# A change to a kernel

A Trainium2 kernel in Tile for eight cores. Each change is traced through the code before it is run; then its result is given, and at the end why.

## The inputs

From the reference program:

~~~python
D_MODEL = 1024
BATCH = 1
SEQ = 2048
DEPTH = 1
CHUNK = 64
SUB_CHUNK = 16
N_SUB = CHUNK // SUB_CHUNK
N_MEM = 256
M_HEADS = 4
M_DK = 128
M_DV = 128
M_QK = M_HEADS * M_DK
M_WIDTH = M_HEADS * M_DV
CONV_W = 4
G_HEADS = 4
G_DK = 64
G_DV = 128
G_QK = G_HEADS * G_DK
G_WIDTH = G_HEADS * G_DV
G_RANK = 16
G_TAU = 16.0
MIX_WIDTH = M_WIDTH + G_WIDTH
X_HEADS = 4
X_DH = D_MODEL // X_HEADS
D_FF = 4 * D_MODEL
ALPHA = (2.0 * DEPTH) ** 0.25
BETA = (8.0 * DEPTH) ** -0.25
LN_EPS = 1e-5
IN_SIZES = (M_QK, M_QK, M_WIDTH, M_WIDTH, M_HEADS, M_HEADS, G_QK, G_QK, G_WIDTH, G_WIDTH, G_RANK)
IN_COLS = sum(IN_SIZES)
IN_SPLITS = tuple(int(s) for s in np.cumsum(IN_SIZES)[:-1])
kernel_name = "hymba_mlstm_gla_deepnorm_memxattn"
_first_inputs = setup_float32
_narrow_inputs = setup_float32
~~~

## The kernel

This version passes the check below. Parts that the changes do not touch are left out, as marked.

~~~python
import math
import ml_dtypes
import numpy as np
import concourse.bass as bass
from concourse import mybir
BF = mybir.dt.bfloat16
F32 = mybir.dt.float32
AF = mybir.ActivationFunctionType
OP = mybir.AluOpType
AX = mybir.AxisListType
ALL8 = ("core_a", "core_b", "hbm")
ALPHA = 2.0 ** 0.25
EPS = 1e-5
LEVELS = (64, 32, 16, 8, 4, 2, 1)
FINE = (16, 8, 4, 2, 1, 0)
C_LV = 0
C_PREF = 7 * 128
C_SUF = 8 * 128
C_ONE = 9 * 128
C_ID = 10 * 128
C_CM = 11 * 128
C_SEL = 12 * 128
C_MSK = 16 * 128
C_END = 16 * 128 + 6 * 32
R_HALO = 0
R_NEG = 1
R_BET = 10
R_END = 10 + 72
def input_shard_spec():
    return {
        "x_wk": (None, None, ALL8),
        "x_wv": (None, None, ALL8),
    }
def const_table():
    u = np.arange(128)[:, None]
    t = np.arange(128)[None, :]
# ... lines 37 to 51 left out
    tt = np.arange(32)[None, :]
# ... lines 53 to 58 left out
    return tab.astype(ml_dtypes.bfloat16)
def rank_table():
    tab = np.zeros((8, R_END), np.float32)
    for r in range(8):
        tab[r, R_HALO] = 1.0 if r > 0 else 0.0
        for q in range(8):
            tab[r, R_NEG + q] = 0.0 if q < r else -1e30
            for j in range(8):
                tab[r, R_BET + q * 8 + j] = 1.0 if q < j < r else 0.0
        for j in range(8):
            tab[r, R_BET + 64 + j] = 1.0 if j < r else 0.0
    return tab
def kernel(tc, ins, outs):
    nc = tc.nc
    out = outs[0]
    V, S, G, T = nc.vector, nc.scalar, nc.gpsimd, nc.tensor
    ctab = nc.inline_tensor(const_table(), name="ctab")
    rtab = nc.inline_tensor(rank_table(), name="rtab")
    eye32 = nc.inline_tensor(np.eye(128, dtype=np.float32), name="eye32")
    PS = bass.MemoryType.PSUM
    pid = nc.sync.partition_id()
    groups = [list(range(8))]
    with tc.tile_pool(name="keep", bufs=1) as kp, tc.tile_pool(
        name="wts", bufs=8
    ) as wp, tc.tile_pool(name="ln", bufs=2) as lp, tc.tile_pool(
        name="ps", bufs=8, space=PS
    ) as pp:
        def bank(dtype=F32):
            return pp.tile([128, 512 if dtype == F32 else 1024], dtype, tag="b", name="bk")
        def wtile(src, shape="p a c"):
            t = wp.tile([128, 8, 512], BF, tag="w", name="w")
            nc.sync.dma_start(out=t[:], in_=src.rearrange("(a p) c -> p a c", p=128))
            return t
        def wtile2(src):
            t = wp.tile([128, 4, 1024], BF, tag="w", name="w2")
            nc.sync.dma_start(out=t[:], in_=src.rearrange("(a p) c -> p a c", p=128))
            return t
        cb = kp.tile([128, C_END], BF, name="cb")
        rt = kp.tile([128, R_END], F32, name="rt")
        idf = kp.tile([128, 128], F32, name="idf")
        vT = kp.tile([128, 88], F32, name="vT")
        eps = kp.tile([128, 2], F32, name="eps")
        hT = kp.tile([128, 8, 260], BF, name="hT")
        h1T = kp.tile([128, 8, 256], BF, name="h1T")
        kvall = kp.tile([128, 8, 512], BF, name="kvall")
        scall = kp.tile([128, 8, 10], F32, name="scall")
        ident = cb[:, C_ID : C_ID + 128]
        V.memset(eps[:, 0:1], EPS)
        V.memset(eps[:, 1:2], EPS / (ALPHA * ALPHA))
        def ln_stats(halves, n, epscol):
            st = lp.tile([128, 2, 6], F32, tag="st", name="st")
            for i, hv in enumerate(halves):
                V.bn_stats(st[:n, i, :], hv)
            mv = lp.tile([128, 2], F32, tag="mv", name="mv")
            V.bn_aggr(mv[:n], st[:n].rearrange("p a b -> p (a b)"))
            rs = lp.tile([128, 2], F32, tag="rs", name="rs")
            S.activation(rs[:n, 0:1], mv[:n, 1:2], AF.Ln, bias=eps[:n, epscol : epscol + 1])
            S.activation(rs[:n, 0:1], rs[:n, 0:1], AF.Exp, scale=-0.5)
            V.scalar_tensor_tensor(rs[:n, 1:2], mv[:n, 0:1], -1.0, rs[:n, 0:1], OP.mult, OP.mult)
            return mv, rs
        def ln_to_T(halves, epscol, dst, off, gcol, tt):
            mv, rs = ln_stats(halves, 128, epscol)
            xh = lp.tile([128, 1024], BF, tag="xh", name="xh")
            V.tensor_scalar(xh[:, 0:512], halves[0], mv[:, 0:1], rs[:, 0:1], OP.subtract, OP.mult)
            S.activation(xh[:, 512:1024], halves[1], AF.Identity, bias=rs[:, 1:2], scale=rs[:, 0:1])
            pt = bank(BF)
            for k in range(8):
                T.transpose(pt[:, k * 128 : (k + 1) * 128], xh[:, k * 128 : (k + 1) * 128], ident)
            for k in range(8):
                d = dst[:, k, off + tt * 128 : off + tt * 128 + 128]
                i = pt[:, k * 128 : (k + 1) * 128]
                if k % 2 == 0:
                    V.tensor_scalar(d, i, vT[:, gcol + k : gcol + k + 1], vT[:, gcol + 8 + k : gcol + 9 + k], OP.mult, OP.add)
                else:
                    S.activation(d, i, AF.Identity, bias=vT[:, gcol + 8 + k : gcol + 9 + k], scale=vT[:, gcol + k : gcol + k + 1])
        with tc.tile_pool(name="mix", bufs=1) as mp:
            def share(tag, shape, name, dt=BF):
                return mp.tile(shape, dt, tag=tag, name=name)
            stall = mp.tile([128, 8, 772], BF, name="stall")
            xm = share("xm", [128, 4, 1024], "xm")
            x = xm[:, 0:2]
            mem = xm[:, 2:4]
            xh3 = share("t1", [128, 1024], "xh3")
            xin = ins["x"][0].rearrange("(a p) d -> p a d", p=128)
            xr = ins["x"][0].rearrange("(c r) d -> c r d", c=8)
            S.dma_start(out=mem, in_=ins["mem"][0].rearrange("(a p) d -> p a d", p=128))
            S.dma_start(out=cb[:], in_=ctab[:, :])
            wk = share("t2", [128, 8, 128], "wk")
            wv = share("t3", [128, 8, 128], "wv")
            S.dma_start(out=wk[:], in_=ins["x_wk"][0].rearrange("(a p) c -> p a c", p=128))
            S.dma_start(out=wv[:], in_=ins["x_wv"][0].rearrange("(a p) c -> p a c", p=128))
            nc.sync.dma_start(out=x, in_=xin[:, bass.ds(pid * 2, 2), :])
            nc.sync.dma_start(out=xh3[0:3, :], in_=xr[bass.ds((pid + 7) % 8, 1), 253:256, :].rearrange("c r d -> (c r) d"))
            nc.sync.dma_start(out=rt[:], in_=rtab[bass.ds(pid, 1), :].rearrange("a b -> (a b)").partition_broadcast(128))
            G.dma_start(out=idf[:], in_=eye32[:, :])
            vrow = mp.tile([128, 128], BF, name="vrow")
            G.dma_start(out=vrow[40:48, :], in_=ins["ln_in_g"].rearrange("(k p) -> k p", p=128))
            G.dma_start(out=vrow[48:56, :], in_=ins["ln_in_b"].rearrange("(k p) -> k p", p=128))
            G.dma_start(out=vrow[0:32, :], in_=ins["conv_w"][0].rearrange("j (k p) -> (j k) p", p=128))
            G.dma_start(out=vrow[32:40, :], in_=ins["conv_b"][0].rearrange("(k p) -> k p", p=128))
            for i, nm in enumerate(("ln1_g", "ln1_b", "ln2_g", "ln2_b")):
                G.dma_start(out=vrow[56 + 8 * i : 64 + 8 * i, :], in_=ins[nm][0].rearrange("(k p) -> k p", p=128))
            wi = ins["w_in"][0]
            wg = mp.tile([128, 8, 24], BF, name="wg")
            nc.sync.dma_start(out=wg[:, :, 0:8], in_=wi[:, 2048:2056].rearrange("(a p) c -> p a c", p=128))
            nc.sync.dma_start(out=wg[:, :, 8:24], in_=wi[:, 3592:3608].rearrange("(a p) c -> p a c", p=128))
            gbias = mp.tile([128, 2], BF, name="gbias")
            G.dma_start(out=gbias[0:4, 0:1], in_=ins["m_i_bias"].rearrange("a b -> b a"))
            G.dma_start(out=gbias[32:36, 1:2], in_=ins["m_f_bias"].rearrange("a b -> b a"))
            glw = mp.tile([128, 256], BF, name="glw")
            G.dma_start(out=glw[0:16, :], in_=ins["g_lr_w"][0])
            G.dma_start(out=glw[16:17, :], in_=ins["g_lr_b"][:, :])
            gbc = mp.tile([128, 1024], BF, name="gbc")
            G.dma_start(out=gbc[:, 0:512], in_=ins["m_norm_g"][0].partition_broadcast(128))
            G.dma_start(out=gbc[:, 512:1024], in_=ins["g_norm_g"][0].partition_broadcast(128))
            w_mk = wtile(wi[:, 512:1024])
            w_mv = wtile(wi[:, 1024:1536])
            w_gqk = wtile(wi[:, 2056:2568])
            w_gv = wtile(wi[:, 2568:3080])
            w_mq = wtile(wi[:, 0:512])
            w_mo = wtile(wi[:, 1536:2048])
            w_gg = wtile(wi[:, 3080:3592])
            w_o = [wtile(ins["w_out"][0][:, i * 512 : (i + 1) * 512]) for i in range(2)]
            w_q = [wtile(ins["x_wq"][0][:, i * 512 : (i + 1) * 512]) for i in range(2)]
            w_xo = [wtile(ins["x_wo"][0][:, i * 512 : (i + 1) * 512]) for i in range(2)]
            w_f1 = [wtile(ins["w_ff1"][0][:, i * 512 : (i + 1) * 512]) for i in range(8)]
            w_f2 = [wtile2(ins["w_ff2"][0][i * 512 : (i + 1) * 512, :]) for i in range(8)]
            AT = mp.tile([128, 2, 2, 2, 128], BF, name="AT")
            G.memset(AT[:], 0.0)
            vp = mp.tile([128, 2, 4, 130], BF, name="vp")
            G.memset(vp[:, :, :, 128:130], 1.0)
            Sg = mp.tile([128, 2, 256], BF, name="Sg")
            G.memset(Sg[:], 0.0)
            glrT = mp.tile([128, 256], BF, name="glrT")
            G.memset(glrT[0:32, :], 1.0)
            MXS = mp.tile([128, 256], BF, name="MXS")
            G.memset(MXS[:], 0.0)
            ones4 = mp.tile([128, 256], F32, name="ones4")
            G.memset(ones4[0:4, :], 1.0)
            sel4 = mp.tile([128, 128], F32, name="sel4")
            G.memset(sel4[0:4, :], 1.0)
            S.preload_act_table_set("natural_log_exp_and_others")
            memT = share("t4", [128, 8, 256], "memT")
            for a in range(2):
                pt = bank(BF)
                for k in range(8):
                    T.transpose(pt[:, k * 128 : (k + 1) * 128], mem[:, a, k * 128 : (k + 1) * 128], ident)
                V.tensor_copy(memT[:, :, a * 128 : (a + 1) * 128], pt[:].rearrange("p (k t) -> p k t", k=8))
            kvm = mp.tile([128, 512], BF, name="kvm")
            pk = bank()
            for k in range(8):
                T.matmul(pk[:, 0:256], wk[:, k, :], memT[:, k, :], start=(k == 0), stop=(k == 7))
            pv = bank()
            for a in range(2):
                for k in range(8):
                    T.matmul(pv[:, a * 128 : (a + 1) * 128], memT[:, k, a * 128 : (a + 1) * 128], wv[:, k, :], start=(k == 0), stop=(k == 7))
            V.tensor_copy(kvm[:, 0:256], pk[:, 0:256])
            V.tensor_copy(kvm[:, 256:512], pv[:, 0:256])
            ptv = bank(BF)
            T.transpose(ptv[:, 0:88], vrow[0:88, :], ident[0:88, 0:88])
            V.tensor_copy(vT[:], ptv[:, 0:88])
            diag = share("t5", [128, 32, 128], "diag")
            for i in range(32):
                V.tensor_scalar(diag[:, i, :], ident, vT[:, i : i + 1], None, OP.mult)
            for tt in range(2):
                ln_to_T([x[:, tt, 0:512], x[:, tt, 512:1024]], 0, hT, 4, 40, tt)
            mv3, rs3 = ln_stats([xh3[0:3, 0:512], xh3[0:3, 512:1024]], 3, 0)
            xn3 = lp.tile([128, 1024], BF, tag="xh", name="xn3")
# ... lines 227 to 230 left out
            h3 = mp.tile([128, 8, 4], F32, name="h3")
            p3v = p3[:, 0:32].rearrange("p (k t) -> p k t", t=4)[:, :, 0:3]
            V.tensor_tensor(h3[:, :, 0:3], p3v, vT[:, 40:48].unsqueeze(2).to_broadcast([128, 8, 3]), OP.mult)
            V.tensor_tensor(h3[:, :, 0:3], h3[:, :, 0:3], vT[:, 48:56].unsqueeze(2).to_broadcast([128, 8, 3]), OP.add)
            V.tensor_scalar(hT[:, :, 1:4], h3[:, :, 0:3], rt[:, R_HALO : R_HALO + 1], None, OP.mult)
            with tc.collective(replica_groups=groups, shared_outs=[kvall[:], scall[:], stall[:]], sems=3) as cc:
                inc = cc.remote_dma_broadcast_einops(kvall[:], kvm[:], remote_sem=cc.sems[0], repeat="R p f -> S p R f")
                cc.wait_inc(cc.sems[0], inc, acquire=[kvall[:]])
                pg = bank()
                for k in range(8):
                    T.matmul(pg[0:4, 0:256], wg[:, k, 0:4], hT[:, k, 4:260], start=(k == 0), stop=(k == 7))
                for k in range(8):
                    T.matmul(pg[32:36, 0:256], wg[:, k, 4:8], hT[:, k, 4:260], start=(k == 0), stop=(k == 7))
                for k in range(8):
                    T.matmul(pg[64:80, 0:256], wg[:, k, 8:24], hT[:, k, 4:260], start=(k == 0), stop=(k == 7))
# ... lines 246 to 258 left out
                la = mp.tile([128, 2, 256], BF, name="la")
# ... lines 260 to 264 left out
                bb = mp.tile([128, 256], F32, name="bb")
                ccm = mp.tile([128, 256], F32, name="ccm")
                mm = mp.tile([128, 256], F32, name="mm")
# ... lines 268 to 270 left out
                dg8 = mp.tile([128, 8], F32, name="dg8")
# ... lines 272 to 277 left out
                sc = mp.tile([128, 10], F32, name="sc")
                V.tensor_copy(sc[:, 0:4], pr[:, 0:4])
                V.tensor_copy(sc[:, 6:10], pr[:, 4:8])
                cT = mp.tile([128, 2, 4], F32, name="cT")
                V.tensor_scalar(cT[:].rearrange("p a b -> p (a b)"), pr[:, 8:16], -0.5 * math.log(128.0), None, OP.add)
                kwt = mp.tile([128, 2, 4], F32, name="kwt")
                V.tensor_tensor(kwt[:], cT[:], sc[:, 6:10].unsqueeze(1).to_broadcast([128, 2, 4]), OP.subtract)
                S.activation(kwt[:], kwt[:], AF.Exp)
                E = mp.tile([128, 2, 2, 10, 128], BF, name="E")
                for ct in range(2):
                    for tt in range(2):
# ... lines 289 to 294 left out
                        T.matmul(e2[:, 128:256], lo, cb[:, C_ONE : C_ONE + 128], start=False, stop=True)
                        T.matmul(e0[:], lh, cb[:, 0:512], start=True, stop=True)
                        T.matmul(e1[:], lh, cb[:, 512:1024], start=True, stop=True)
                        if tt == 1:
                            V.tensor_copy(sc[:, 4 + ct : 5 + ct], e2[:, 255:256])
                        S.activation(E[:, ct, tt, 8:10, :].rearrange("p a b -> p (a b)"), e2[:, 0:256], AF.Exp)
                        S.activation(E[:, ct, tt, 0:4, :].rearrange("p a b -> p (a b)"), e0[:], AF.Exp)
                        S.activation(E[:, ct, tt, 4:8, :].rearrange("p a b -> p (a b)"), e1[:], AF.Exp)
                inc = cc.remote_dma_broadcast_einops(scall[:], sc[:], remote_sem=cc.sems[1], repeat="R p f -> S p R f")
                cc.wait_inc(cc.sems[1], inc, acquire=[scall[:]])
                u = share("t6", [128, 8, 260], "u")
                def projT(w, ci, dst, n0, n1, scale=None, act=False):
                    p = bank()
                    for k in range(8):
                        T.matmul(p[:, 0 : n1 - n0], w[:, k, ci * 128 : (ci + 1) * 128], hT[:, k, n0:n1], start=(k == 0), stop=(k == 7))
                    if act:
                        S.activation(dst, p[:, 0 : n1 - n0], AF.Copy, scale=scale or 1.0)
                    elif scale:
                        V.tensor_scalar(dst, p[:, 0 : n1 - n0], scale, None, OP.mult)
                    else:
                        V.tensor_copy(dst, p[:, 0 : n1 - n0])
                def projN(w, tt):
                    p = bank()
                    for k in range(8):
                        T.matmul(p[:], hT[:, k, 4 + tt * 128 : 132 + tt * 128], w[:, k, :], start=(k == 0), stop=(k == 7))
                    return p
                qk = share("t4", [128, 8, 256], "qk")
                def conv(c, dst):
                    p = bank()
                    for j in range(4):
                        T.matmul(p[:, 0:256], diag[:, j * 8 + c, :], u[:, c, 1 + j : 257 + j], start=(j == 0), stop=(j == 3))
                    S.activation(dst, p[:, 0:256], AF.Silu, bias=vT[:, 32 + c : 33 + c])
                for c in range(4):
                    projT(w_mk, c, u[:, 4 + c, 1:260], 1, 260)
                for tt in range(2):
                    p = projN(w_mv, tt)
                    V.tensor_copy(vp[:, tt, :, 0:128], p[:].rearrange("p (h e) -> p h e", h=4))
                for c in range(4):
                    conv(4 + c, qk[:, 4 + c, :])
                qg = mp.tile([128, 2, 256], BF, name="qg")
                kg = mp.tile([128, 2, 256], BF, name="kg")
                for c in range(2):
                    projT(w_gqk, 2 + c, kg[:, c, :], 4, 260)
                gv = mp.tile([128, 2, 512], BF, name="gv")
# ... lines 339 to 341 left out
                st = mp.tile([128, 772], BF, name="stm")
# ... lines 343 to 356 left out
                KS = mp.tile([128, 2, 2, 128], BF, name="KS")
# ... lines 358 to 361 left out
                KSt = mp.tile([128, 2, 2, 128], BF, name="KSt")
# ... lines 363 to 368 left out
                p = bank()
                for ct in range(2):
                    for par in range(2):
                        h = 2 * ct + par
                        for tt in range(2):
                            T.matmul(p[par * 64 : par * 64 + 64, ct * 128 : (ct + 1) * 128], KSt[:, ct, tt, par * 64 : par * 64 + 64], gv[:, tt, h * 128 : (h + 1) * 128], start=(tt == 0), stop=(tt == 1))
                V.tensor_copy(st[:, 516:772], p[:, 0:256])
                inc = cc.remote_dma_broadcast_einops(stall[:], st[:], remote_sem=cc.sems[2], repeat="R p f -> S p R f")
                cc.wait_inc(cc.sems[2], inc, acquire=[stall[:]])
            T1 = mp.tile([128, 9, 6, 8], F32, name="T1")
            scv = scall[:, :, 0:6].rearrange("p j h -> p h j")
            betw = rt[:, R_BET : R_BET + 72].rearrange("p (r j) -> p r j", j=8)
            for r in range(9):
                V.tensor_tensor(T1[:, r], scv, betw[:, r, :].unsqueeze(1).to_broadcast([128, 6, 8]), OP.mult)
            A9 = mp.tile([128, 9, 6], F32, name="A9")
            V.tensor_reduce(A9[:].rearrange("p r h -> p (r h)"), T1[:].rearrange("p r h j -> p (r h) j"), AX.X, OP.add)
            V.tensor_tensor(A9[:, 0:8, 0:4], A9[:, 0:8, 0:4], scall[:, :, 0:4], OP.add)
            V.tensor_tensor(A9[:, 0:8, 0:4], A9[:, 0:8, 0:4], scall[:, :, 6:10], OP.add)
            V.tensor_tensor(A9[:], A9[:], rt[:, R_NEG : R_NEG + 9].unsqueeze(2).to_broadcast([128, 9, 6]), OP.add)
            m0 = mp.tile([128, 6], F32, name="m0")
            V.memset(m0[:], 0.0)
            V.tensor_reduce(m0[:, 0:4], A9[:, :, 0:4].rearrange("p r h -> p h r"), AX.X, OP.max)
            w9 = mp.tile([128, 9, 6], F32, name="w9")
            V.tensor_tensor(w9[:], A9[:], m0[:].unsqueeze(1).to_broadcast([128, 9, 6]), OP.subtract)
            S.activation(w9[:], w9[:], AF.Exp)
            Dw = mp.tile([128, 7, 6, 128], BF, name="Dw")
            for r in range(7):
                for h in range(6):
                    V.tensor_scalar(Dw[:, r, h, :], ident, w9[:, r, h : h + 1], None, OP.mult)
            m0d = mp.tile([128, 4], F32, name="m0d")
            m0c = mp.tile([128, 1], F32, name="m0c")
            V.tensor_tensor(m0d[0:4, :], m0[0:4, 0:4], idf[0:4, 0:4], OP.mult)
            V.reduce_sum(m0c[0:4, :], m0d[0:4, :], AX.X)
            mx = share("sff", [128, 256], "mx", F32)
            V.tensor_scalar(mx[0:4, :], mm[0:4, :], m0c[0:4, 0:1], None, OP.max)
            hi = mp.tile([128, 256], BF, name="hi")
# ... lines 405 to 415 left out
            flo = mp.tile([128, 2, 4], F32, name="flo")
            S.activation(flo[:].rearrange("p a b -> p (a b)"), pn[:, 0:8], AF.Exp)
            W = mp.tile([128, 4, 384], BF, name="W")
            bet = share("t2", [128, 4, 256], "bet")
            for h in range(4):
# ... lines 421 to 423 left out
                T.matmul(p[:, 256:512], sl, MXS[0:96, :], start=True, stop=False, skip_group_check=True)
                T.matmul(p[:, 256:384], ident, cb[:, C_CM : C_CM + 128], start=False, stop=False, skip_group_check=True)
                T.matmul(p[:, 384:512], ident, cb[:, C_CM : C_CM + 128], start=False, stop=True, skip_group_check=True)
                S.activation(bet[:, h, :], p[:, 0:256], AF.Exp, bias=m0[:, h : h + 1], scale=-1.0)
                S.activation(W[:, h, 0:256], p[:, 128:384], AF.Exp, bias=cT[:, 0, h : h + 1], scale=-1.0)
                S.activation(W[:, h, 256:384], p[:, 384:512], AF.Exp, bias=cT[:, 1, h : h + 1], scale=-1.0)
            for c in range(4):
                projT(w_mq, c, u[:, c, 1:260], 1, 260)
            for c in range(2):
                projT(w_gqk, c, qg[:, c, :], 4, 260, scale=0.125)
            for c in range(4):
                conv(c, qk[:, c, :])
            gate = mp.tile([128, 2, 1024], BF, name="gate")
            for tt in range(2):
                p = projN(w_mo, tt)
                S.activation(gate[:, tt, 0:512], p[:], AF.Tanh, scale=0.5)
                p = projN(w_gg, tt)
                S.activation(gate[:, tt, 512:1024], p[:], AF.Silu)
            gm = share("t1", [128, 1024], "gm")
            V.tensor_scalar(gm[:, 0:512], gbc[:, 0:512], 0.5 / ALPHA, None, OP.mult)
            V.tensor_scalar(gm[:, 512:1024], gbc[:, 512:1024], 1.0 / ALPHA, None, OP.mult)
            for tt in range(2):
                V.tensor_scalar(gate[:, tt, 0:512], gate[:, tt, 0:512], 1.0, None, OP.add)
                V.tensor_tensor(gate[:, tt, :], gate[:, tt, :], gm[:], OP.mult)
            qb = share("t3", [128, 4, 256], "qb")
            V.tensor_tensor(qb[:], qk[:, 0:4, :], bet[:], OP.mult)
            SW = mp.tile([128, 4, 384], BF, name="SW")
            for h in range(4):
                p = bank()
                kT = qk[:, 4 + h, :]
                T.matmul(p[:, 0:128], kT[:, 0:128], qk[:, h, 128:256], start=True, stop=True)
                T.matmul(p[:, 128:256], kT[:, 0:128], qk[:, h, 0:128], start=True, stop=True)
                T.matmul(p[:, 256:384], kT[:, 128:256], qk[:, h, 128:256], start=True, stop=True)
                V.tensor_tensor(SW[:, h, :], p[:, 0:384], W[:, h, :], OP.mult)
            QLf = share("t5", [128, 32, 128], "QL")
            QL = QLf[:, 0:28].rearrange("p (i l) s -> p i l s", i=4)
            KLf = share("xm", [128, 4, 1024], "KL")
            KL = KLf[:].rearrange("p a b -> p (a b)")[:, 0:3584].rearrange("p (i l s) -> p i l s", i=4, l=7)
            Ev = E[:].rearrange("p c t l s -> p (c t) l s")
            kgf = kg[:].rearrange("p c (t s) -> p (c t) s", t=2)
            qgf = qg[:].rearrange("p c (t s) -> p (c t) s", t=2)
            V.tensor_tensor(KL, Ev[:, :, 0:7, :], kgf.unsqueeze(2).to_broadcast([128, 4, 7, 128]), OP.mult)
            V.tensor_tensor(QL, Ev[:, :, 0:7, :], qgf.unsqueeze(2).to_broadcast([128, 4, 7, 128]), OP.mult)
            QI = mp.tile([128, 2, 2, 128], BF, name="QI")
            QO = mp.tile([128, 2, 128], BF, name="QO")
            KO = mp.tile([128, 2, 128], BF, name="KO")
# ... lines 470 to 473 left out
            AO = mp.tile([128, 2, 2, 128], BF, name="AO")
            Ad = mp.tile([128, 2, 4, 32], BF, name="Ad")
            for par in range(2):
# ... lines 477 to 500 left out
                tmp = mp.tile([128, 6, 4, 32], F32, name="tmp")
# ... lines 502 to 509 left out
            Cb = mp.tile([128, 4, 130], BF, name="Cb")
# ... lines 511 to 526 left out
            for tt in range(2):
                y = lp.tile([128, 1024], BF, tag="y", name="y")
# ... lines 529 to 550 left out
                sm = lp.tile([128, 10, 8], F32, tag="sm", name="sm")
                bs = lp.tile([128, 8, 6], F32, tag="bs", name="bs")
                mvs = lp.tile([128, 8, 2], F32, tag="mvs", name="mvs")
# ... lines 554 to 564 left out
                V.memset(sm[:, 1, 4:8], 1.0)
                V.reciprocal(sm[:, 1, 0:4], sm[:, 0, 0:4])
                V.tensor_tensor(sm[:, 2, 0:4], mvs[:, 0:4, 1], sm[:, 1, 0:4], OP.mult)
                V.tensor_tensor(sm[:, 2, 0:4], sm[:, 2, 0:4], sm[:, 1, 0:4], OP.mult)
                V.tensor_tensor(sm[:, 2, 4:8], mvs[:, 4:8, 0], mvs[:, 4:8, 0], OP.mult)
                V.tensor_tensor(sm[:, 2, 4:8], sm[:, 2, 4:8], mvs[:, 4:8, 1], OP.add)
                S.activation(sm[:, 3, :], sm[:, 2, :], AF.Ln, bias=eps[:, 0:1])
                S.activation(sm[:, 3, :], sm[:, 3, :], AF.Exp, scale=-0.5)
                V.tensor_tensor(sm[:, 4, :], sm[:, 3, :], sm[:, 1, :], OP.mult)
                V.scalar_tensor_tensor(sm[:, 5, 0:4], mvs[:, 0:4, 0], -1.0, sm[:, 4, 0:4], OP.mult, OP.mult)
                for h in range(4):
                    S.activation(y[:, h * 128 : (h + 1) * 128], ph[h // 2][:, (h % 2) * 129 : (h % 2) * 129 + 128], AF.Identity, bias=sm[:, 5, h : h + 1], scale=sm[:, 4, h : h + 1])
                V.tensor_tensor(y[:, 0:512], y[:, 0:512], gate[:, tt, 0:512], OP.mult)
                for h in range(4):
                    V.scalar_tensor_tensor(y[:, 512 + h * 128 : 640 + h * 128], pgo[:, h * 128 : (h + 1) * 128], sm[:, 4, 4 + h : 5 + h], gate[:, tt, 512 + h * 128 : 640 + h * 128], OP.mult, OP.mult)
# ... lines 580 to 584 left out
                S.copy(yT[:, 4:8, tt * 128 : (tt + 1) * 128], ptv2[:, 4:8])
            def proj_res(lhs, ws, res, roff, tt):
                zs = []
                for i in range(2):
                    p = bank()
                    for k in range(8):
                        T.matmul(p[:], lhs[:, k, tt * 128 : (tt + 1) * 128], ws[i][:, k, :], start=(k == 0), stop=False, skip_group_check=True)
                    for k in range(4):
                        T.matmul(p[:, k * 128 : (k + 1) * 128], res[:, 4 * i + k, roff + tt * 128 : roff + tt * 128 + 128], ident, start=False, stop=(k == 3), skip_group_check=True)
                    zs.append(p[:])
                return zs
# ... lines 596 to 598 left out
        with tc.tile_pool(name="att", bufs=1, reuse_waits="tile") as ap:
            h2T = ap.tile([128, 8, 256], BF, name="h2T")
            qx = ap.tile([128, 8, 256], BF, name="qx")
            oT = ap.tile([128, 8, 256], BF, name="oT")
            hid = ap.tile([128, 32, 256], BF, name="hid")
            og = [ap.tile([128, 8, 1024], BF, name=f"og{i}") for i in range(2)]
            g3 = ap.tile([128, 2048], BF, name="g3")
# ... lines 606 to 608 left out
            for tt in range(2):
# ... lines 610 to 618 left out
                Pm = ap.tile([128, 4, 256], BF, name="Pm", tag="Pm", bufs=2)
                sx = ap.tile([128, 3, 4], F32, name="sx", tag="sx", bufs=2)
# ... lines 621 to 635 left out
            for tt in range(2):
                ts_ = slice(tt * 128, tt * 128 + 128)
                PT = ap.tile([128, 8, 128], BF, name="PT", tag="PT", bufs=2)
# ... lines 639 to 659 left out
            def ffn1(c, n0, n1):
                p = bank()
                for k in range(8):
                    T.matmul(p[:, 0 : n1 - n0], w_f1[c // 4][:, k, (c % 4) * 128 : (c % 4 + 1) * 128], h2T[:, k, n0:n1], start=(k == 0), stop=(k == 7))
                r = ap.tile([128, 256], BF, name="r", tag="r", bufs=3)
                S.activation(r[:, 0 : n1 - n0], p[:, 0 : n1 - n0], AF.Relu, scale=rsc)
                V.tensor_tensor(hid[:, c, n0:n1], r[:, 0 : n1 - n0], r[:, 0 : n1 - n0], OP.mult)
# ... lines 667 to 672 left out
            with tc.collective(replica_groups=groups, shared_outs=[og[0][:], og[1][:]], sems=2) as cc:
                for tt in range(2):
# ... lines 675 to 683 left out
                    of = ap.tile([128, 1024], BF, name="of", tag="of", bufs=2)
# ... lines 685 to 689 left out
                    inc = cc.remote_dma_broadcast_einops(og[tt][:], of[:], remote_sem=cc.sems[tt], repeat="R p f -> S p R f")
                    cc.wait_inc(cc.sems[tt], inc, acquire=[og[tt][:]])
            ov = out[0].rearrange("(r a p) d -> a p r d", r=8, a=2)
            for tt in range(2):
                nc.sync.dma_start(out=ov[tt], in_=og[tt][:])
~~~

## The check

Each version is built for the chip and then run in the instruction-level simulator with its race detector on. The run must end, and the outputs must be finite and agree with the reference within bounds. A version can fail by a data race, a semaphore race, a deadlock, NaN or inf, wrong values, a read of memory that it has not written, or a refusal by the build. The simulator fills memory that was never written with NaN and refuses most reads of bytes that still belong to an earlier tile. Tile gives a tile its slot at its first write; tiles of one tag take their slots in the order in which the code first writes them, while other ready work may be reordered; a deadlock over slots is found when the kernel is built.

## Change 1, to the kernel above

~~~diff
--- before.py
+++ after.py
@@ -85,26 +85,34 @@
     ) as pp:
         def bank(dtype=F32):
             return pp.tile([128, 512 if dtype == F32 else 1024], dtype, tag="b", name="bk")
-        def wtile(src, shape="p a c"):
-            t = wp.tile([128, 8, 512], BF, tag="w", name="w")
-            nc.sync.dma_start(out=t[:], in_=src.rearrange("(a p) c -> p a c", p=128))
+        def raw(i):
+            return getattr(i, "ins", i)
+        def dep(later, earlier, sync=True):
+            cls = mybir.DependencyClass.Sync if sync else mybir.DependencyClass.NoSync
+            tc.add_manual_dep(raw(later), raw(earlier).name, mybir.DependencyInfo(cls, mybir.DependencyReason.DATA), reason="pacing")
+        wq_hist = []
+        def paced(i):
+            if len(wq_hist) >= 2:
+                dep(i, wq_hist[-2])
+            wq_hist.append(i)
+            return i
+        def wtile(src, cols=512):
+            t = wp.tile([128, 4096 // cols, cols], BF, tag="w", name="w")
+            paced(nc.sync.dma_start(out=t[:], in_=src.rearrange("(a p) c -> p a c", p=128)))
             return t
         def wtile2(src):
-            t = wp.tile([128, 4, 1024], BF, tag="w", name="w2")
-            nc.sync.dma_start(out=t[:], in_=src.rearrange("(a p) c -> p a c", p=128))
-            return t
+            return wtile(src, 1024)
         cb = kp.tile([128, C_END], BF, name="cb")
         rt = kp.tile([128, R_END], F32, name="rt")
         idf = kp.tile([128, 128], F32, name="idf")
         vT = kp.tile([128, 88], F32, name="vT")
-        eps = kp.tile([128, 2], F32, name="eps")
+        eps = kp.tile([128, 8], F32, name="eps")
         hT = kp.tile([128, 8, 260], BF, name="hT")
         h1T = kp.tile([128, 8, 256], BF, name="h1T")
         kvall = kp.tile([128, 8, 512], BF, name="kvall")
         scall = kp.tile([128, 8, 10], F32, name="scall")
         ident = cb[:, C_ID : C_ID + 128]
-        V.memset(eps[:, 0:1], EPS)
-        V.memset(eps[:, 1:2], EPS / (ALPHA * ALPHA))
+        G.memset(eps[:], -0.5)
         def ln_stats(halves, n, epscol):
             st = lp.tile([128, 2, 6], F32, tag="st", name="st")
             for i, hv in enumerate(halves):
@@ -112,8 +120,8 @@
             mv = lp.tile([128, 2], F32, tag="mv", name="mv")
             V.bn_aggr(mv[:n], st[:n].rearrange("p a b -> p (a b)"))
             rs = lp.tile([128, 2], F32, tag="rs", name="rs")
-            S.activation(rs[:n, 0:1], mv[:n, 1:2], AF.Ln, bias=eps[:n, epscol : epscol + 1])
-            S.activation(rs[:n, 0:1], rs[:n, 0:1], AF.Exp, scale=-0.5)
+            V.tensor_scalar(rs[:n, 1:2], mv[:n, 1:2], EPS if epscol == 0 else EPS / (ALPHA * ALPHA), None, OP.add)
+            G.tensor_tensor(rs[:n, 0:1], rs[:n, 1:2], eps[:n, 0:1], OP.pow)
             V.scalar_tensor_tensor(rs[:n, 1:2], mv[:n, 0:1], -1.0, rs[:n, 0:1], OP.mult, OP.mult)
             return mv, rs
         def ln_to_T(halves, epscol, dst, off, gcol, tt):
@@ -141,44 +149,48 @@
             xh3 = share("t1", [128, 1024], "xh3")
             xin = ins["x"][0].rearrange("(a p) d -> p a d", p=128)
             xr = ins["x"][0].rearrange("(c r) d -> c r d", c=8)
-            S.dma_start(out=mem, in_=ins["mem"][0].rearrange("(a p) d -> p a d", p=128))
-            S.dma_start(out=cb[:], in_=ctab[:, :])
-            wk = share("t2", [128, 8, 128], "wk")
-            wv = share("t3", [128, 8, 128], "wv")
-            S.dma_start(out=wk[:], in_=ins["x_wk"][0].rearrange("(a p) c -> p a c", p=128))
-            S.dma_start(out=wv[:], in_=ins["x_wv"][0].rearrange("(a p) c -> p a c", p=128))
-            nc.sync.dma_start(out=x, in_=xin[:, bass.ds(pid * 2, 2), :])
+            nc.sync.dma_start(out=ident, in_=ctab[:, C_ID : C_ID + 128])
+            vrow = mp.tile([128, 128], BF, name="vrow")
+            S.dma_start(out=vrow[40:48, :], in_=ins["ln_in_g"].rearrange("(k p) -> k p", p=128))
+            S.dma_start(out=vrow[48:56, :], in_=ins["ln_in_b"].rearrange("(k p) -> k p", p=128))
+            S.dma_start(out=vrow[0:32, :], in_=ins["conv_w"][0].rearrange("j (k p) -> (j k) p", p=128))
+            S.dma_start(out=vrow[32:40, :], in_=ins["conv_b"][0].rearrange("(k p) -> k p", p=128))
+            nc.sync.dma_start(out=x[:, 0:1], in_=xin[:, bass.ds(pid * 2, 1), :])
+            nc.sync.dma_start(out=x[:, 1:2], in_=xin[:, bass.ds(pid * 2 + 1, 1), :])
             nc.sync.dma_start(out=xh3[0:3, :], in_=xr[bass.ds((pid + 7) % 8, 1), 253:256, :].rearrange("c r d -> (c r) d"))
-            nc.sync.dma_start(out=rt[:], in_=rtab[bass.ds(pid, 1), :].rearrange("a b -> (a b)").partition_broadcast(128))
-            G.dma_start(out=idf[:], in_=eye32[:, :])
-            vrow = mp.tile([128, 128], BF, name="vrow")
-            G.dma_start(out=vrow[40:48, :], in_=ins["ln_in_g"].rearrange("(k p) -> k p", p=128))
-            G.dma_start(out=vrow[48:56, :], in_=ins["ln_in_b"].rearrange("(k p) -> k p", p=128))
-            G.dma_start(out=vrow[0:32, :], in_=ins["conv_w"][0].rearrange("j (k p) -> (j k) p", p=128))
-            G.dma_start(out=vrow[32:40, :], in_=ins["conv_b"][0].rearrange("(k p) -> k p", p=128))
+            wi = ins["w_in"][0]
+            wg = mp.tile([128, 8, 24], BF, name="wg")
+            S.dma_start(out=wg[:, :, 0:8], in_=wi[:, 2048:2056].rearrange("(a p) c -> p a c", p=128))
+            S.dma_start(out=wg[:, :, 8:24], in_=wi[:, 3592:3608].rearrange("(a p) c -> p a c", p=128))
+            glw = mp.tile([128, 256], BF, name="glw")
+            S.dma_start(out=glw[0:16, :], in_=ins["g_lr_w"][0])
+            S.dma_start(out=glw[16:17, :], in_=ins["g_lr_b"][:, :])
             for i, nm in enumerate(("ln1_g", "ln1_b", "ln2_g", "ln2_b")):
                 G.dma_start(out=vrow[56 + 8 * i : 64 + 8 * i, :], in_=ins[nm][0].rearrange("(k p) -> k p", p=128))
-            wi = ins["w_in"][0]
-            wg = mp.tile([128, 8, 24], BF, name="wg")
-            nc.sync.dma_start(out=wg[:, :, 0:8], in_=wi[:, 2048:2056].rearrange("(a p) c -> p a c", p=128))
-            nc.sync.dma_start(out=wg[:, :, 8:24], in_=wi[:, 3592:3608].rearrange("(a p) c -> p a c", p=128))
             gbias = mp.tile([128, 2], BF, name="gbias")
             G.dma_start(out=gbias[0:4, 0:1], in_=ins["m_i_bias"].rearrange("a b -> b a"))
             G.dma_start(out=gbias[32:36, 1:2], in_=ins["m_f_bias"].rearrange("a b -> b a"))
-            glw = mp.tile([128, 256], BF, name="glw")
-            G.dma_start(out=glw[0:16, :], in_=ins["g_lr_w"][0])
-            G.dma_start(out=glw[16:17, :], in_=ins["g_lr_b"][:, :])
-            gbc = mp.tile([128, 1024], BF, name="gbc")
-            G.dma_start(out=gbc[:, 0:512], in_=ins["m_norm_g"][0].partition_broadcast(128))
-            G.dma_start(out=gbc[:, 512:1024], in_=ins["g_norm_g"][0].partition_broadcast(128))
             w_mk = wtile(wi[:, 512:1024])
+            nc.sync.dma_start(out=cb[:, 0:C_ID], in_=ctab[:, 0:C_ID])
+            nc.sync.dma_start(out=rt[:], in_=rtab[bass.ds(pid, 1), :].rearrange("a b -> (a b)").partition_broadcast(128))
+            nc.sync.dma_start(out=idf[:], in_=eye32[:, :])
             w_mv = wtile(wi[:, 1024:1536])
             w_gqk = wtile(wi[:, 2056:2568])
             w_gv = wtile(wi[:, 2568:3080])
             w_mq = wtile(wi[:, 0:512])
+            nc.sync.dma_start(out=cb[:, C_ID + 128 :], in_=ctab[:, C_ID + 128 :])
             w_mo = wtile(wi[:, 1536:2048])
+            gbc = mp.tile([128, 1024], BF, name="gbc")
+            nc.sync.dma_start(out=gbc[:, 0:512], in_=ins["m_norm_g"][0].partition_broadcast(128))
+            nc.sync.dma_start(out=gbc[:, 512:1024], in_=ins["g_norm_g"][0].partition_broadcast(128))
             w_gg = wtile(wi[:, 3080:3592])
+            paced(nc.sync.dma_start(out=mem, in_=ins["mem"][0].rearrange("(a p) d -> p a d", p=128)))
+            wk = share("t2", [128, 8, 128], "wk")
+            wv = share("t3", [128, 8, 128], "wv")
+            paced(nc.sync.dma_start(out=wk[:], in_=ins["x_wk"][0].rearrange("(a p) c -> p a c", p=128)))
+            paced(nc.sync.dma_start(out=wv[:], in_=ins["x_wv"][0].rearrange("(a p) c -> p a c", p=128)))
             w_o = [wtile(ins["w_out"][0][:, i * 512 : (i + 1) * 512]) for i in range(2)]
+            w_o_dma = wq_hist[-2]
             w_q = [wtile(ins["x_wq"][0][:, i * 512 : (i + 1) * 512]) for i in range(2)]
             w_xo = [wtile(ins["x_wo"][0][:, i * 512 : (i + 1) * 512]) for i in range(2)]
             w_f1 = [wtile(ins["w_ff1"][0][:, i * 512 : (i + 1) * 512]) for i in range(8)]
@@ -198,28 +210,14 @@
             sel4 = mp.tile([128, 128], F32, name="sel4")
             G.memset(sel4[0:4, :], 1.0)
             S.preload_act_table_set("natural_log_exp_and_others")
-            memT = share("t4", [128, 8, 256], "memT")
-            for a in range(2):
-                pt = bank(BF)
-                for k in range(8):
-                    T.transpose(pt[:, k * 128 : (k + 1) * 128], mem[:, a, k * 128 : (k + 1) * 128], ident)
-                V.tensor_copy(memT[:, :, a * 128 : (a + 1) * 128], pt[:].rearrange("p (k t) -> p k t", k=8))
-            kvm = mp.tile([128, 512], BF, name="kvm")
-            pk = bank()
-            for k in range(8):
-                T.matmul(pk[:, 0:256], wk[:, k, :], memT[:, k, :], start=(k == 0), stop=(k == 7))
-            pv = bank()
-            for a in range(2):
-                for k in range(8):
-                    T.matmul(pv[:, a * 128 : (a + 1) * 128], memT[:, k, a * 128 : (a + 1) * 128], wv[:, k, :], start=(k == 0), stop=(k == 7))
-            V.tensor_copy(kvm[:, 0:256], pk[:, 0:256])
-            V.tensor_copy(kvm[:, 256:512], pv[:, 0:256])
             ptv = bank(BF)
             T.transpose(ptv[:, 0:88], vrow[0:88, :], ident[0:88, 0:88])
             V.tensor_copy(vT[:], ptv[:, 0:88])
             diag = share("t5", [128, 32, 128], "diag")
-            for i in range(32):
-                V.tensor_scalar(diag[:, i, :], ident, vT[:, i : i + 1], None, OP.mult)
+            dv4 = diag[:].rearrange("p (j c) q -> p j c q", j=4)
+            vw4 = vT[:, 0:32].rearrange("p (j c) -> p j c", j=4)
+            for c in (4, 5, 6, 7, 0, 1, 2, 3):
+                G.tensor_tensor(dv4[:, :, c, :], ident.unsqueeze(1).to_broadcast([128, 4, 128]), vw4[:, :, c : c + 1].to_broadcast([128, 4, 128]), OP.mult)
             for tt in range(2):
                 ln_to_T([x[:, tt, 0:512], x[:, tt, 512:1024]], 0, hT, 4, 40, tt)
             mv3, rs3 = ln_stats([xh3[0:3, 0:512], xh3[0:3, 512:1024]], 3, 0)
@@ -234,8 +232,6 @@
             V.tensor_tensor(h3[:, :, 0:3], h3[:, :, 0:3], vT[:, 48:56].unsqueeze(2).to_broadcast([128, 8, 3]), OP.add)
             V.tensor_scalar(hT[:, :, 1:4], h3[:, :, 0:3], rt[:, R_HALO : R_HALO + 1], None, OP.mult)
             with tc.collective(replica_groups=groups, shared_outs=[kvall[:], scall[:], stall[:]], sems=3) as cc:
-                inc = cc.remote_dma_broadcast_einops(kvall[:], kvm[:], remote_sem=cc.sems[0], repeat="R p f -> S p R f")
-                cc.wait_inc(cc.sems[0], inc, acquire=[kvall[:]])
                 pg = bank()
                 for k in range(8):
                     T.matmul(pg[0:4, 0:256], wg[:, k, 0:4], hT[:, k, 4:260], start=(k == 0), stop=(k == 7))
@@ -299,7 +295,7 @@
                             V.tensor_copy(sc[:, 4 + ct : 5 + ct], e2[:, 255:256])
                         S.activation(E[:, ct, tt, 8:10, :].rearrange("p a b -> p (a b)"), e2[:, 0:256], AF.Exp)
                         S.activation(E[:, ct, tt, 0:4, :].rearrange("p a b -> p (a b)"), e0[:], AF.Exp)
-                        S.activation(E[:, ct, tt, 4:8, :].rearrange("p a b -> p (a b)"), e1[:], AF.Exp)
+                        elast = S.activation(E[:, ct, tt, 4:8, :].rearrange("p a b -> p (a b)"), e1[:], AF.Exp)
                 inc = cc.remote_dma_broadcast_einops(scall[:], sc[:], remote_sem=cc.sems[1], repeat="R p f -> S p R f")
                 cc.wait_inc(cc.sems[1], inc, acquire=[scall[:]])
                 u = share("t6", [128, 8, 260], "u")
@@ -323,7 +319,9 @@
                     p = bank()
                     for j in range(4):
                         T.matmul(p[:, 0:256], diag[:, j * 8 + c, :], u[:, c, 1 + j : 257 + j], start=(j == 0), stop=(j == 3))
-                    S.activation(dst, p[:, 0:256], AF.Silu, bias=vT[:, 32 + c : 33 + c])
+                    i = S.activation(dst, p[:, 0:256], AF.Silu, bias=vT[:, 32 + c : 33 + c])
+                    dep(i, elast, sync=False)
+                    return i
                 for c in range(4):
                     projT(w_mk, c, u[:, 4 + c, 1:260], 1, 260)
                 for tt in range(2):
@@ -372,9 +370,45 @@
                         h = 2 * ct + par
                         for tt in range(2):
                             T.matmul(p[par * 64 : par * 64 + 64, ct * 128 : (ct + 1) * 128], KSt[:, ct, tt, par * 64 : par * 64 + 64], gv[:, tt, h * 128 : (h + 1) * 128], start=(tt == 0), stop=(tt == 1))
-                V.tensor_copy(st[:, 516:772], p[:, 0:256])
+                dep(w_o_dma, V.tensor_copy(st[:, 516:772], p[:, 0:256]))
                 inc = cc.remote_dma_broadcast_einops(stall[:], st[:], remote_sem=cc.sems[2], repeat="R p f -> S p R f")
                 cc.wait_inc(cc.sems[2], inc, acquire=[stall[:]])
+                for c in range(4):
+                    projT(w_mq, c, u[:, c, 1:260], 1, 260)
+                for c in range(2):
+                    projT(w_gqk, c, qg[:, c, :], 4, 260, scale=0.125)
+                for c in range(4):
+                    conv(c, qk[:, c, :])
+                gate = mp.tile([128, 2, 1024], BF, name="gate")
+                for tt in range(2):
+                    p = projN(w_mo, tt)
+                    S.activation(gate[:, tt, 0:512], p[:], AF.Tanh, scale=0.5)
+                    p = projN(w_gg, tt)
+                    silu_last = S.activation(gate[:, tt, 512:1024], p[:], AF.Silu)
+                gm = share("t1", [128, 1024], "gm")
+                V.tensor_scalar(gm[:, 0:512], gbc[:, 0:512], 0.5 / ALPHA, None, OP.mult)
+                V.tensor_scalar(gm[:, 512:1024], gbc[:, 512:1024], 1.0 / ALPHA, None, OP.mult)
+                for tt in range(2):
+                    V.tensor_scalar(gate[:, tt, 0:512], gate[:, tt, 0:512], 1.0, None, OP.add)
+                    V.tensor_tensor(gate[:, tt, :], gate[:, tt, :], gm[:], OP.mult)
+                memT = share("t8", [128, 8, 256], "memT")
+                for a in range(2):
+                    pt = bank(BF)
+                    for k in range(8):
+                        T.transpose(pt[:, k * 128 : (k + 1) * 128], mem[:, a, k * 128 : (k + 1) * 128], ident)
+                    V.tensor_copy(memT[:, :, a * 128 : (a + 1) * 128], pt[:].rearrange("p (k t) -> p k t", k=8))
+                kvm = mp.tile([128, 512], BF, name="kvm")
+                pk = bank()
+                for k in range(8):
+                    T.matmul(pk[:, 0:256], wk[:, k, :], memT[:, k, :], start=(k == 0), stop=(k == 7))
+                pv = bank()
+                for a in range(2):
+                    for k in range(8):
+                        T.matmul(pv[:, a * 128 : (a + 1) * 128], memT[:, k, a * 128 : (a + 1) * 128], wv[:, k, :], start=(k == 0), stop=(k == 7))
+                V.tensor_copy(kvm[:, 0:256], pk[:, 0:256])
+                V.tensor_copy(kvm[:, 256:512], pv[:, 0:256])
+                inc = cc.remote_dma_broadcast_einops(kvall[:], kvm[:], remote_sem=cc.sems[0], repeat="R p f -> S p R f")
+                cc.wait_inc(cc.sems[0], inc, acquire=[kvall[:]])
             T1 = mp.tile([128, 9, 6, 8], F32, name="T1")
             scv = scall[:, :, 0:6].rearrange("p j h -> p h j")
             betw = rt[:, R_BET : R_BET + 72].rearrange("p (r j) -> p r j", j=8)
@@ -390,11 +424,10 @@
             V.tensor_reduce(m0[:, 0:4], A9[:, :, 0:4].rearrange("p r h -> p h r"), AX.X, OP.max)
             w9 = mp.tile([128, 9, 6], F32, name="w9")
             V.tensor_tensor(w9[:], A9[:], m0[:].unsqueeze(1).to_broadcast([128, 9, 6]), OP.subtract)
-            S.activation(w9[:], w9[:], AF.Exp)
+            dep(S.activation(w9[:], w9[:], AF.Exp), silu_last, sync=False)
             Dw = mp.tile([128, 7, 6, 128], BF, name="Dw")
             for r in range(7):
-                for h in range(6):
-                    V.tensor_scalar(Dw[:, r, h, :], ident, w9[:, r, h : h + 1], None, OP.mult)
+                G.tensor_tensor(Dw[:, r], ident.unsqueeze(1).to_broadcast([128, 6, 128]), w9[:, r, :].unsqueeze(2).to_broadcast([128, 6, 128]), OP.mult)
             m0d = mp.tile([128, 4], F32, name="m0d")
             m0c = mp.tile([128, 1], F32, name="m0c")
             V.tensor_tensor(m0d[0:4, :], m0[0:4, 0:4], idf[0:4, 0:4], OP.mult)
@@ -427,27 +460,9 @@
                 S.activation(bet[:, h, :], p[:, 0:256], AF.Exp, bias=m0[:, h : h + 1], scale=-1.0)
                 S.activation(W[:, h, 0:256], p[:, 128:384], AF.Exp, bias=cT[:, 0, h : h + 1], scale=-1.0)
                 S.activation(W[:, h, 256:384], p[:, 384:512], AF.Exp, bias=cT[:, 1, h : h + 1], scale=-1.0)
-            for c in range(4):
-                projT(w_mq, c, u[:, c, 1:260], 1, 260)
-            for c in range(2):
-                projT(w_gqk, c, qg[:, c, :], 4, 260, scale=0.125)
-            for c in range(4):
-                conv(c, qk[:, c, :])
-            gate = mp.tile([128, 2, 1024], BF, name="gate")
-            for tt in range(2):
-                p = projN(w_mo, tt)
-                S.activation(gate[:, tt, 0:512], p[:], AF.Tanh, scale=0.5)
-                p = projN(w_gg, tt)
-                S.activation(gate[:, tt, 512:1024], p[:], AF.Silu)
-            gm = share("t1", [128, 1024], "gm")
-            V.tensor_scalar(gm[:, 0:512], gbc[:, 0:512], 0.5 / ALPHA, None, OP.mult)
-            V.tensor_scalar(gm[:, 512:1024], gbc[:, 512:1024], 1.0 / ALPHA, None, OP.mult)
-            for tt in range(2):
-                V.tensor_scalar(gate[:, tt, 0:512], gate[:, tt, 0:512], 1.0, None, OP.add)
-                V.tensor_tensor(gate[:, tt, :], gate[:, tt, :], gm[:], OP.mult)
             qb = share("t3", [128, 4, 256], "qb")
             V.tensor_tensor(qb[:], qk[:, 0:4, :], bet[:], OP.mult)
-            SW = mp.tile([128, 4, 384], BF, name="SW")
+            SW = share("t8", [128, 4, 384], "SW")
             for h in range(4):
                 p = bank()
                 kT = qk[:, 4 + h, :]
@@ -462,7 +477,7 @@
             Ev = E[:].rearrange("p c t l s -> p (c t) l s")
             kgf = kg[:].rearrange("p c (t s) -> p (c t) s", t=2)
             qgf = qg[:].rearrange("p c (t s) -> p (c t) s", t=2)
-            V.tensor_tensor(KL, Ev[:, :, 0:7, :], kgf.unsqueeze(2).to_broadcast([128, 4, 7, 128]), OP.mult)
+            G.tensor_tensor(KL, Ev[:, :, 0:7, :], kgf.unsqueeze(2).to_broadcast([128, 4, 7, 128]), OP.mult)
             V.tensor_tensor(QL, Ev[:, :, 0:7, :], qgf.unsqueeze(2).to_broadcast([128, 4, 7, 128]), OP.mult)
             QI = mp.tile([128, 2, 2, 128], BF, name="QI")
             QO = mp.tile([128, 2, 128], BF, name="QO")
@@ -568,8 +583,8 @@
                 V.tensor_tensor(sm[:, 2, 0:4], sm[:, 2, 0:4], sm[:, 1, 0:4], OP.mult)
                 V.tensor_tensor(sm[:, 2, 4:8], mvs[:, 4:8, 0], mvs[:, 4:8, 0], OP.mult)
                 V.tensor_tensor(sm[:, 2, 4:8], sm[:, 2, 4:8], mvs[:, 4:8, 1], OP.add)
-                S.activation(sm[:, 3, :], sm[:, 2, :], AF.Ln, bias=eps[:, 0:1])
-                S.activation(sm[:, 3, :], sm[:, 3, :], AF.Exp, scale=-0.5)
+                V.tensor_scalar(sm[:, 2, :], sm[:, 2, :], EPS, None, OP.add)
+                G.tensor_tensor(sm[:, 3, :], sm[:, 2, :], eps[:], OP.pow)
                 V.tensor_tensor(sm[:, 4, :], sm[:, 3, :], sm[:, 1, :], OP.mult)
                 V.scalar_tensor_tensor(sm[:, 5, 0:4], mvs[:, 0:4, 0], -1.0, sm[:, 4, 0:4], OP.mult, OP.mult)
                 for h in range(4):
~~~

### Trace

1. Inventory of the diff, in order.
 - Helpers: `raw`, `dep`, `paced` and `wq_hist`; `wtile` gains `cols`, `wtile2` calls it; tag "w" stays, 8 slots.
 - `eps` grows from [128,2] to [128,8] and holds -0.5, by `G.memset`.
 - `ln_stats`: Ln/Exp become a V add and a G `pow`.
 - Loads: `cb` in three pieces, `x` in two, small vectors to S or sync, `mem`/`wk`/`wv` late and paced, `w_o_dma` saved.
 - `memT`/`kvm` block removed here; `diag` becomes 8 G products.
 - The `kvall` broadcast and wait leave the top of the collective.
 - `elast`; NoSync dep in `conv`.
 - `dep(w_o_dma, ...)`; q projections, gate, `memT` (tag t8), `kvm` and the `kvall` exchange now follow the `stall` wait.
 - `w9` Exp gets a NoSync dep; `Dw` becomes 7 G products.
 - Old q/gate block removed; `SW` moves to t8.
 - `KL` goes to G; the `sm` Ln/Exp become add and `pow`.

2. `wtile`: for 512 columns the shape is [128, 8, 512]; for 1024 it is [128, 4, 1024]. A `w_ff2` slice has 512 rows, so a=4 matches. Both are 8192 bytes per partition, as before. Both callers receive the tile.

3. Pacing. History runs mk, mv, gqk, gv, mq, mo, gg, mem, wk, wv, o0, o1. First trips: mk and mv wait for nothing, gqk waits for mk. `mem` waits for mo, `wk` for gg, o0 for wk, o1 for wv. When `w_o_dma = wq_hist[-2]` runs, o1 is last, so the name holds o0. Each edge points backward, so these edges alone close no cycle among themselves.

4. Does `dep(w_o_dma, V.tensor_copy(st[:, 516:772], ...))` make a cycle, as the DMA is written earlier than the copy? The copy needs KSt, gv and hT, hence w_gqk and w_gv, and before them in tag order come w_mk and w_mv. These are slots 1 to 4 of 8. Slots 5 to 7 are mq, mo, gg; o0 takes the eighth, free. None of those seven first writes comes after o0 in tag order. o1 is ninth and takes a slot when an earlier weight is released. The copy needs no tile behind o0: `mem`, `wk` and `wv` are on other tags. The graph is therefore acyclic. The edge names an instruction traced later; it is drawn at compile time, so both ends exist by then.

5. Does the sync queue block behind o0? A queue in program order would place nothing that the copy needs after o0: `cb`, `rt`, `idf`, `gbc` are all issued before it. The later ones are weights of the same tag, and the outputs. That closes the hang suspicion for local work.

6. PSUM tag "b", 8 banks. The moved blocks call `bank()` at their new places and are read straight after by V or S. Could NoSync edges invert the bank order? `conv`'s Silu waits for `elast`, whose bank is allocated before any conv bank. `w9` Exp waits for `silu_last`, again earlier. Neither points against bank order.

7. `eps`: writer `G.memset(eps[:], -0.5)` covers all 8 columns. `eps[:n, 0:1]` and `eps[:]` are read as exponents. Printed lines no longer read it as a bias. In `ln_stats`, `rs[:, 1:2]` = variance + EPS (or EPS/ALPHA²), `rs[:, 0:1]` = that to -0.5, and column 1 is then overwritten by the negative mean product. Variance is at least 0, so the base is positive. In `sm`, row 2 gets EPS in place, row 3 is [128,8] against an [128,8] exponent. Values equal exp(-0.5 ln). All operands are fp32 in SBUF, which GpSimd can reach; the Trainium skill does not say whether its `pow` is encoded.

8. Loads. `cb`: [0,1280), [1280,1408), [1408,C_END) together cover the table. `x`: slices pid*2 and pid*2+1, the same two blocks. `vrow` rows 0–31, 32–39, 40–55 and 56–87 are all written before the 88-row transpose. Could moving loads from G to S/sync meet a cast? The Trainium skill, in "DMA: Bandwidth & Descriptors", allows casts only from GpSimd. `idf`, `rt` and `cb` match their inline tables. For `ln_in_g`, `conv_w`, `m_norm_g`, `g_lr_w` and the rest the dtype is not printed. The passing code takes x, mem, w_in and the projection weights by HWDGE straight into BF tiles, so these inputs arrive as bf16; a separate width for the vectors is not shown. This suspicion stays small, not fully closed.

9. `diag`: `dv4[:, :, c, :]` addresses index j*8+c, as `conv` reads. For c=4 it writes 4, 12, 20, 28; for c=3, last, 3, 11, 19, 27. All 32 entries are filled. `vw4[:, :, c:c+1]` gives vT column j*8+c, equal to the old `vT[:, i:i+1]`. Shapes are [128,4,128] on all three operands.

10. `Dw`: `ident` broadcast over 6 heads and `w9[:, r, :]` over 128 columns reproduce the 42 old products; r runs 0 to 6. `KL` on G has the same operands as on V, none in PSUM. Consecutive Pool instructions are not a barrier between cores, but every operand here is partition-aligned and Tile generates the semaphores.

11. Tags. t4: only `qk` remains printed. t8: `memT` (4096 bytes), then `SW` (3072), written after memT's readers, the pk and pv matmuls. t2: `wk` then `bet`; t3: `wv` then `qb`; both readers precede in code and need only `mem`, `wk`, `wv`, which do not depend on o0. t1: `xh3` then `gm`; xh3 is read by `ln_stats` and the halo lines. xm: `KL` comes after the memT transposes. Net growth is about 1 KiB, since SW's own 3 KiB goes away.

12. Moved reads: `w_mq`, `w_gqk`, `w_mo`, `w_gg`, hT, diag and gbc are all written before. `u[:, 0:4, 1:260]` is written by `projT` before `conv` reads columns 1 to 259. `gate` and `qg` keep their names for `QL` and y. `bet` is still produced before `qb`.

13. Collective. Removing the early pair takes away the wait on sems[0]; it returns after the `stall` wait with the same `kvall` acquire, inside the `with`. Each core runs send 1, wait 1, send 2, wait 2, send 0, wait 0, with a separate semaphore per exchange, so no increment of one can satisfy another. `kvm` is fully written, columns 0–255 and 256–511, before the send. The visible use of `kvall` lies in the attention section, after the wait. No core sends later than a peer needs in a circular way.

14. `pv`: two closed groups share a bank. The Trainium skill, page "PSUM — Partial Sum Buffer", says `first_mm` clears bits and leaves data, so a=1 does not harm the finished a=0 columns.

15. Weighing. No certain fault appears. The riskiest new access is the o0 DMA held on a later copy; it is closed by step 4, as that copy needs only the first four weight slots. Residual risk: `pow` on GpSimd, the unprinted dtype of the small vectors, and left-out lines that might use `eps` or t8. The forecast is that the version passes.

Verdict before the run: it passes the check (chance of passing: 77 in 100).

### Result

The version passed the check.

## Why change 1 passed

A near version deadlocked:

~~~text
concourse.bass_interp.DeadlockException: Deadlock detected!
Tile memT_757 (needed by I-767, InstTensorCopy from kernel.py::399) is waiting for a slot of tag 't4' of pool 'mix' (bufs=1); all of that tag's slots are held by qk_443.
Tile w_188 (needed by I-189, InstDMACopy from kernel.py::101) is waiting for a slot of tag 'w' (without tag= or offset=, a tile's tag is its name) of pool 'wts' (bufs=8); all of that tag's slots are held by w_172, w_174, w_176, w_178, w_180, w_182, w_184, w_186.
If the tiles on a line above must be live at the same time, raise bufs= for their tag or give some of them another tag.
[cut]
~~~

From that version to this one:

~~~diff
--- before.py
+++ after.py
@@ -392,5 +392,5 @@
                     V.tensor_scalar(gate[:, tt, 0:512], gate[:, tt, 0:512], 1.0, None, OP.add)
                     V.tensor_tensor(gate[:, tt, :], gate[:, tt, :], gm[:], OP.mult)
-                memT = share("t4", [128, 8, 256], "memT")
+                memT = share("t8", [128, 8, 256], "memT")
                 for a in range(2):
                     pt = bank(BF)
@@ -463,5 +463,5 @@
             qb = share("t3", [128, 4, 256], "qb")
             V.tensor_tensor(qb[:], qk[:, 0:4, :], bet[:], OP.mult)
-            SW = mp.tile([128, 4, 384], BF, name="SW")
+            SW = share("t8", [128, 4, 384], "SW")
             for h in range(4):
                 p = bank()
~~~

The risk is the moved `memT` block. It now runs after `conv` has written `qk`, which holds tag t4 and is read until `qb` and the SW matmuls. `memT` must be written before that.

With `memT` on t4, a loop follows from the code. The pool has bufs=1. `memT` waits for `qk` to be released. `qk` is read by `V.tensor_tensor(qb[:], qk[:, 0:4, :], bet[:], OP.mult)`. `bet` shares t2 with `wk` and `qb` shares t3 with `wv`, and those are released only after the pk and pv matmuls, which read `memT`. The message names the first link: memT_757 waits for t4, held by qk_443. The rest of the loop is likely, since the message does not print it.

`memT = share("t8", [128, 8, 256], "memT")` removes that link. The new tenant pair is `memT` then `SW`. For its slot `SW` waits only for the pk and pv matmuls, and `memT` waits for nothing that `SW` produces, so t8 has no loop. It costs 4096 bytes instead of SW's 3072.

The message's second line, w_188 waiting with eight weights held, is not traced to a cause. The edit touches only the t4/t8 tags and the run then passes, so it is likely a consequence. A simulator pass settles nothing about the chip.

The trace in hindsight. The decisive step is 11, which puts `memT` before `SW` on t8 and notes that only `qk` is printed on t4. It does not follow `qk`'s late readers through `bet` and `qb`, so the loop that the tag avoids is missing, and step 15 names the o0 DMA as the riskiest access instead.

Step 13 is false in "Each core runs send 1, wait 1, send 2, wait 2, send 0, wait 0": the three `cc.wait_inc` calls execute nothing by default, and it is later users of the acquired buffers, among others, that wait. Its conclusion stands. The same step's "The visible use of `kvall` lies in the attention section" is also false: no printed line there reads `kvall`, so that use could only be in left-out lines.

Step 4's count of eight agrees with the message. The pass settles, for this check, the small-vector dtype doubt of step 8 and left-out uses of t8. Steps 8 and 11 rested on unprinted dtypes and lines.

To carry over. When a block is moved later past the first write of another tile on its bufs=1 tag, follow that tile's last readers: if they need slots that only the moved block's own readers release, the tags form a loop.
